# A change to a kernel

A Trainium2 kernel in raw Bass. Each change is traced through the code before it is run; then its result is given, and at the end why.

## The inputs

From the reference program:

~~~python
D_MODEL = 1024
BATCH = 1
SEQ = 256
DEPTH = 1
GRID_W = 64
CTX_LEN = 256
D_MIX = D_MODEL
GLA_WIDTH = D_MIX // 2
GLA_HEADS = 4
GLA_DV = GLA_WIDTH // GLA_HEADS
GLA_DK = GLA_DV // 2
GLA_QK = GLA_HEADS * GLA_DK
GATE_RANK = 16
GATE_NORMALIZER = 16.0
CHUNK = 64
CONV_WIDTH = D_MIX - GLA_WIDTH
CONV_K = 3
N_EXPERTS = 32
TOP_K = 4
D_FF = D_MODEL
SWIGLU_LIMIT = 7.0
SWIGLU_ALPHA = 1.702
MOE_BLOCK = 256
EPS = 1e-6
Q_END = GLA_QK
K_END = Q_END + GLA_QK
V_END = K_END + GLA_WIDTH
R_END = V_END + GLA_WIDTH
AF_END = R_END + GATE_RANK
AB_END = AF_END + GATE_RANK
B_END = AB_END + CONV_WIDTH
C_END = B_END + CONV_WIDTH
PROJ_WIDTH = C_END + CONV_WIDTH
PROJ_SPLITS = (Q_END, K_END, V_END, R_END, AF_END, AB_END, B_END, C_END)
kernel_name = 'hybrid_gla_shortconv_moe_dit'
_drawn_inputs = setup_inputs
def setup_inputs(seed: int = 0) -> dict:
    key = jax.random.key(seed)
    ks = jax.random.split(key, 23)
    def nrm(k, shape, scale):
        return jax.random.normal(k, shape, jnp.float32) * scale
    return {
        'x': nrm(ks[0], (BATCH, SEQ, D_MODEL), 1.0),
        'c': nrm(ks[1], (BATCH, D_MODEL), 1.0),
        'ctx': nrm(ks[2], (BATCH, CTX_LEN, D_MODEL), 1.0),
        'c_ctx': nrm(ks[3], (D_MODEL,), 1.0),
        'w_ada': nrm(ks[4], (DEPTH, D_MODEL, 6 * D_MODEL), D_MODEL ** -0.5),
        'b_ada': nrm(ks[5], (DEPTH, 6 * D_MODEL), 0.01),
        'norm1_w': 1.0 + nrm(ks[6], (DEPTH, D_MODEL), 0.02),
        'w_in': nrm(ks[7], (DEPTH, D_MODEL, PROJ_WIDTH), D_MODEL ** -0.5),
        'a_up_f': nrm(ks[8], (DEPTH, GATE_RANK, GLA_QK), GATE_RANK ** -0.5),
        'a_bias_f': nrm(ks[9], (DEPTH, GLA_QK), 0.5),
        'a_up_b': nrm(ks[10], (DEPTH, GATE_RANK, GLA_QK), GATE_RANK ** -0.5),
        'a_bias_b': nrm(ks[11], (DEPTH, GLA_QK), 0.5),
        'gla_norm_w': 1.0 + nrm(ks[12], (DEPTH, GLA_DV), 0.02),
        'conv_w': nrm(ks[13], (DEPTH, CONV_K, CONV_WIDTH), CONV_K ** -0.5),
        'w_out': nrm(ks[14], (DEPTH, D_MIX, D_MODEL), D_MIX ** -0.5),
        'norm2_w': 1.0 + nrm(ks[15], (DEPTH, D_MODEL), 0.02),
        'router_w': nrm(ks[16], (DEPTH, D_MODEL, N_EXPERTS), D_MODEL ** -0.5),
        'router_b': nrm(ks[17], (DEPTH, N_EXPERTS), 0.01),
        'w_gu': nrm(ks[18], (DEPTH, N_EXPERTS, D_MODEL, 2 * D_FF), D_MODEL ** -0.5),
        'b_gu': nrm(ks[19], (DEPTH, N_EXPERTS, 2 * D_FF), 0.01),
        'w_dn': nrm(ks[20], (DEPTH, N_EXPERTS, D_FF, D_MODEL), D_FF ** -0.5),
        'b_dn': nrm(ks[21], (DEPTH, N_EXPERTS, D_MODEL), 0.01),
        'final_norm_w': 1.0 + nrm(ks[22], (D_MODEL,), 0.02),
    }
def setup_inputs(seed=0):
    import zlib
    import numpy as np
    out = dict(_drawn_inputs(seed))
    spreads = {}
    factors = {'gla_norm_w': 10.329,
     'router_b': 11.22,
     'b_gu': 8.0,
     'b_dn': 29.017,
     'final_norm_w': 24.199,
     'norm2_w': 2.675}
    for name, (base, spread) in spreads.items():
        noise = np.random.default_rng([zlib.crc32(name.encode()), seed]).standard_normal(out[name].shape)
        drawn = base * np.exp(spread * noise) if base else spread * noise
        out[name] = jnp.asarray(drawn.astype(out[name].dtype))
    for name, factor in factors.items():
        out[name] = (out[name] * factor).astype(out[name].dtype)
    return out
~~~

## The kernel

This version passes the check below. Parts that the changes do not touch are left out, as marked.

~~~python
from contextlib import ExitStack
import concourse.bass as bass
from concourse import mybir
F32 = mybir.dt.float32
F32R = mybir.dt.float32r
BF16 = mybir.dt.bfloat16
I32 = mybir.dt.int32
U32 = mybir.dt.uint32
ALU = mybir.AluOpType
ACT = mybir.ActivationFunctionType
AX = mybir.AxisListType
P = 128
D = 1024
KC = D // P
NT = 512
SEQ = 256
GRID_W = 64
HEADS, DK, DV = 4, 64, 128
QK = HEADS * DK
GLA_W = HEADS * DV
CONV_W = D - GLA_W
RANK = 16
CH = 64
NCH = SEQ // CH
E = 32
TOPK = 4
FF = D
LIMIT, ALPHA, EPS = 7.0, 1.702, 1e-6
GATE_NORM = 16.0
# ... lines 30 to 33 left out
TOK = 64
ITEMS = E + (SEQ * TOPK - E) // TOK
GROUP = 4
GROUPS = -(-ITEMS // GROUP)
ICOLS = GROUPS * GROUP + 1
SLOTS = 6
GU, DN = 4, 2
SPLIT = 6
PIECE = SPLIT // 2
HI_BUFS = 3
WHOLE = KC - SPLIT
HEAD_TILES = ([("ada", NT * n) for n in range(5)]
# ... lines 46 to 49 left out
NHEAD = len(HEAD_TILES)
FIRST_SLOT = (-NHEAD) % SLOTS
def head_slot(t):
    return (t + FIRST_SLOT) % SLOTS
def head_nth(t):
    return sum(head_slot(u) == head_slot(t) for u in range(t))
LAST_JOB = ([f"ada{a}" for a in range(5)] + ["qk3", "v3", "r1", "c1", "x1", "b1"]
            + [f"ada{a}" for a in range(5, 10)] + ["wo01", "wo11", "ada10", "ada11"])
HEAD_USES = [sum(head_slot(t) == j for t in range(NHEAD)) for j in range(SLOTS)]
JOBS = {}
BANK_USES = [0] * 8
def add_job(name, bank):
    JOBS[name] = (bank, BANK_USES[bank])
    BANK_USES[bank] += 1
def plan_jobs():
# ... lines 65 to 67 left out
    def job(name, banks):
        n = turn.get(banks, 0)
        turn[banks] = n + 1
        add_job(name, banks[n % len(banks)])
# ... lines 72 to 75 left out
        for half in range(2):
# ... lines 77 to 94 left out
        for half in range(2):
# ... lines 96 to 110 left out
    job("ada9", (1, 0))
    for half in range(2):
        for t in range(2):
            job(f"wo{half}{t}", (4, 5, 6))
    for t in range(10, 12):
        job(f"ada{t}", (1, 0))
    for t in range(2):
        for half in range(2):
            job(f"h2T{t}{half}", (2, 3))
    job("logits", (7,))
    job("rank", (0,))
    job("turn", (1,))
    job("start", (7,))
    job("items", (2,))
    job("bias0", (3,))
    job("bias1", (4,))
def hybrid_layer(nc, x, c, ctx_tok, c_ctx, w_ada, b_ada, norm1_w, w_in, a_up_f, a_bias_f, a_up_b, a_bias_b,
                 gla_norm_w, conv_w, w_out, norm2_w, router_w, router_b, w_gu, b_gu, w_dn, b_dn,
                 final_norm_w, out):
    plan_jobs()
    with ExitStack() as stack:
        base = (nc.sbuf_base + 63) // 64 * 64
        cursor = [base]
        def at(name, shape, dt=F32, offset=None):
            n = 4
            for s in shape[1:]:
                n *= s
            if dt == BF16:
                n //= 2
            n = (n + 31) // 32 * 32
            o = cursor[0] if offset is None else offset
            if offset is None:
                cursor[0] += n
            return nc.alloc_sbuf_tensor_at(name, shape, dt, offset=o)
        ring = at("ring", [P, SLOTS, KC, NT])
        ring_lo = [at(f"ring_lo{j}", [P, KC, NT], F32R, offset=base + 4 * KC * NT * j) for j in range(SLOTS)]
        hn2_at = cursor[0]
# ... lines 148 to 152 left out
        bias_items = at("bias_items", [P, 16, ICOLS])
        item_pos = at("item_pos", [P, 2, ICOLS])
        item_w = at("item_w", [P, 2, ICOLS])
        ident = at("ident", [P, P])
        slot_no = at("slot_no", [P, 2, TOK])
        ones = at("ones", [P, P])
        fold = at("fold", [P, TOK])
        table = at("table", [1, ICOLS + 1], I32)
        eps_col = at("eps_col", [P, 1])
        one_col = at("one_col", [P, 1])
        loop_at = cursor[0]
        xs = at("xs", [P, KC, 2 * TOK], F32R)
        gu_rows = at("gu_rows", [P, GU * NT])
        act_st = at("act_st", [P, KC, 2 * TOK], F32R)
        parts_at = cursor[0]
        hn2_parts = at("hn2_parts", [P, 2, 3, D], BF16)
        w_hi = at("w_hi", [P, HI_BUFS, 2, PIECE, NT], F32R)
        ident_bf = at("ident_bf", [P, P], BF16)
        y_hi = at("y_hi", [P, D], F32R)
        y_lo = at("y_lo", [P, D], F32R)
        pick = at("pick", [P, 2, 2 * TOK], BF16)
        pick_w = at("pick_w", [P, 2, 2 * TOK])
        put = at("put", [P, SEQ], F32R)
        slot_w = at("slot_w", [P, 1])
        gu_b = at("gu_b", [P, 2, 4, TOK])
        gu_c = at("gu_c", [P, 2, 4, TOK])
        sig = at("sig", [P, 2, 2, TOK])
        gated = at("gated", [P, 2, 2, TOK])
        act_full = at("act_full", [P, 2, 2, TOK])
        assert cursor[0] <= nc.sbuf_usable_end, (cursor[0], nc.sbuf_usable_end)
        cursor[0] = loop_at
        hnT_at = cursor[0]
        hnT = at("hnT", [P, 2, KC, SEQ])
        st_at = cursor[0]
        assert parts_at == st_at
        states = at("states", [P, 4, NCH, DV])
        mod = at("mod", [P, 2, D])
        resid = at("resid", [P, 2, D], offset=cursor[0])
        g1_bc = at("g1_bc", [P, D])
        norm_bc = at("norm_bc", [P, D])
        bias_at = cursor[0]
        ada_bias = at("ada_bias", [P, 2, NT])
        v_at = cursor[0]
        v_rows = at("v_rows", [P, 4, GLA_W])
        k_ctx = at("k_ctx", [P, 2, QK])
        yT = at("yT", [P, KC, SEQ])
        gate_at = cursor[0]
        aT = at("aT", [2 * RANK, 2 * SEQ])
        up_blk = at("up_blk", [2 * RANK, 2 * QK])
        a_bias = at("a_bias", [P, 2 * QK])
        la_at = cursor[0]
        la = at("la", [P, 4, 2 * QK])
        cmix_at = cursor[0]
        c_mix = at("c_mix", [P, KC, 2, 64])
        call_at = cursor[0]
# ... lines 208 to 217 left out
        sums = at("sums", [P, 16])
        rstd = at("rstd", [P, 16])
        decay = at("decay", [P, 4, 2 * NCH])
        assert cursor[0] <= nc.sbuf_usable_end, (cursor[0], nc.sbuf_usable_end)
        x_mix = at("x_mix", [P, 4, D], offset=hn2_at)
        k_end = at("k_end", [P, 4, 2, QK], offset=hn2_at)
        ada_bias4 = at("ada_bias4", [P, 4, NT], offset=v_at)
        r_rows = at("r_rows", [P, 2, GLA_W], offset=h1_at)
        qk_rows = at("qk_rows", [P, 2, 2 * QK], offset=h1_at + 4096)
        q_dec = at("q_dec", [P, 4, SEQ], offset=la_at)
        k_inv = at("k_inv", [P, 4, SEQ], offset=la_at + 4096)
        scores = at("scores", [P, 2, HEADS, 2, CH], offset=cmix_at)
        conv_u = at("conv_u", [P, 4, SEQ], offset=hnT_at + 8192)
        conv_y = at("conv_y", [P, 4, SEQ], offset=hnT_at + 12288)
        o_rows = at("o_rows", [P, 2, GLA_W], offset=hnT_at + 8192)
        o_sq = at("o_sq", [P, 2, GLA_W], offset=hnT_at + 12288)
        keep = at("keep", [P, HEADS, 2, CH], offset=gate_at)
        scaled = at("scaled", [P, GLA_W], offset=gate_at + 2048)
        h2T = at("h2T", [P, KC, SEQ], offset=hnT_at)
        bgu_rows = at("bgu_rows", [E, 2 * FF], offset=hnT_at + 8192)
        bdn_rows = at("bdn_rows", [E, D], offset=hnT_at + 4096)
        r_w = at("r_w", [P, KC, E], offset=cmix_at)
        rt_at = cmix_at + 1024
        r_b = at("r_b", [P, E], offset=rt_at)
        logit = at("logit", [P, 2, E], offset=rt_at + 128)
        top = at("top", [P, 2, 8], offset=rt_at + 384)
        top_i = at("top_i", [P, 2, 8], U32, offset=rt_at + 448)
        top_f = at("top_f", [P, 2, TOPK], offset=rt_at + 512)
        soft = at("soft", [P, 2, TOPK], offset=rt_at + 544)
        soft_s = at("soft_s", [P, 2], offset=rt_at + 576)
        soft_r = at("soft_r", [P, 2], offset=rt_at + 608)
        w_top = at("w_top", [P, 2, TOPK], offset=rt_at + 640)
        sel = at("sel", [P, 2, E], offset=rt_at + 672)
        w_full = at("w_full", [P, 2, E], offset=rt_at + 928)
        pos = at("pos", [P, 2, E], offset=rt_at + 1184)
        e_no = at("e_no", [P, E], offset=rt_at + 1440)
        i_no = at("i_no", [P, ICOLS], offset=rt_at + 1568)
        i_no64 = at("i_no64", [P, ICOLS], offset=rt_at + 1792)
        limits = at("limits", [E, 3], offset=rt_at + 2016)
        more = at("more", [E, 3], offset=rt_at + 2048)
# ... lines 258 to 264 left out
        routeT = at("routeT", [E, 2, SEQ], offset=call_at + 2048)
# ... lines 266 to 270 left out
        bank = [stack.enter_context(nc.psum_tensor(f"bank{b}", [P, NT], F32)) for b in range(8)]
        acc = bank[0:4]
# ... lines 273 to 275 left out
        def sem(name):
            return stack.enter_context(nc.semaphore(name))
        def sems(name, n):
            return [sem(f"{name}{i}") for i in range(n)]
# ... lines 280 to 282 left out
        read = sems("bank_read", 8)
# ... lines 284 to 286 left out
        l_xres, l_norm2, l_router, l_bgu, l_bdn, l_fin, stored = (
            sem(n) for n in ("load_xres", "load_norm2", "load_router", "load_bgu", "load_bdn", "load_fin", "stored"))
        pool_step = sem("pool_step")
        step, at_step = [0], {}
        c_sigd, c_silud, c_ready = sem("c_sigmoid"), sem("c_silu"), sem("c_cols")
        ada_used = sem("ada_bias_used")
        mod_ready = sem("mod_ready")
        sq_done, rs_sqrt, rs_done, hn_step, hn_ready = (
            sem(n) for n in ("squares", "roots", "rstd_ready", "hn_scaled", "hn_ready"))
        z_step, e_step, ln_step, la_ready = (sem(n) for n in ("z_step", "exp_step", "ln_step", "la_ready"))
        k_ready, bx, qd_ready = sem("k_end_ready"), sem("b_exp"), sem("qk_decayed")
        conv_step, yconv, st_step, sc_zero = (
            sem(n) for n in ("conv_step", "y_conv", "state_step", "scores_zeroed"))
        o_step, o_sum, o_root, r_sig, r_silu, y_ready = (
            sem(n) for n in ("o_step", "o_sum", "o_root", "r_sigmoid", "r_silu", "y_rows"))
        h1_ready, h_sq, h_root, h_step, hn2_ready = (
            sem(n) for n in ("h1_ready", "h_sq", "h_root", "h_step", "hn2_ready"))
        rt, rt_exp, rt_sel, rt_pos, rt_own, rt_T, tab_ready, it_ready = (
            sem(n) for n in ("route_step", "route_exp", "selected", "positions", "owners", "routeT_ready",
                             "table_ready", "items_ready"))
        part_a, part_r, part_b, part_c = sem("part_0"), sem("part_0_rest"), sem("part_1"), sem("part_2")
        acc_open = sem("acc_open")
        hi_done, lo_done = sem("w_hi_done"), sem("w_lo_done")
        rows_out, folded = sem("gu_rows_out"), sem("folded")
        biased, gate_c, up_c, sig_done, gated_s, actf, acth, act_ready = (
            sem(n) for n in ("gu_biased", "gate_clamped", "up_clamped", "sigmoid", "gated", "act_full",
                                  "act_hi", "act_ready"))
        scattered, turned, put_ready, slot_w_ready = (
            sem(n) for n in ("scattered", "pick_turned", "put_ready", "slot_w_ready"))
        pick_ready, pickw_ready = sem("pick_ready"), sem("pick_w_ready")
        gathered, xs_hi_s, xs_ready = sem("gathered"), sem("xs_hi_ready"), sem("xs_ready")
        yhi_s, ylo_s = sems("y_hi_ready", 2), sems("y_lo_ready", 2)
        f_step, f_sq, f_root = sem("final_step"), sem("final_sq"), sem("final_root")
        def await_bank(eng, name):
            b, n = JOBS[name]
            if n:
                eng.wait_ge(read[b], n)
            return bank[b]
        def await_job(eng, name):
            b, n = JOBS[name]
            eng.wait_ge(full[b], n + 1)
            return bank[b]
        def after_job(eng, name):
            b, n = JOBS[name]
            eng.wait_ge(full[b], n + 1)
        def filled(ins, name):
            ins.then_inc(full[JOBS[name][0]], 1)
        def was_read(ins, name):
            ins.then_inc(read[JOBS[name][0]], 1)
        def after_read(eng, name):
            b, n = JOBS[name]
            eng.wait_ge(read[b], n + 1)
        def tok(g):
            return lambda k: hnT[:, g // 2, k, (g % 2) * P:(g % 2 + 1) * P]
        block = stack.enter_context(nc.Block())
        @block.sync
        def _(sp):
            source = {"ada": w_ada[0], "in": w_in[0], "out": w_out[0]}
            sp.dma_start(c_rows[0:KC, :], c[0].rearrange("(k p) -> k p", p=P)).then_inc(l_c, 16)
            sp.dma_start(c_rows[KC:2 * KC, :], c_ctx.rearrange("(k p) -> k p", p=P)).then_inc(l_c, 16)
            for t, (what, col) in enumerate(HEAD_TILES):
                j, n = head_slot(t), head_nth(t)
                if n:
                    after_job(sp, LAST_JOB[t - SLOTS])
                sp.dma_start(ring[:, j], source[what].rearrange("(k p) n -> p k n", p=P)[:, :, col:col + NT])\
                    .then_inc(landed[j], 16)
                if t in (1, 2):
                    half, src = t - 1, (x, ctx_tok)[t - 1]
                    sp.dma_start(x_mix[half * 64:half * 64 + 64], src[0].rearrange("(m p) n -> p m n", p=64))\
                        .then_inc(l_x, 16)
            for j in range(SLOTS):
                after_job(sp, LAST_JOB[NHEAD - SLOTS + j])
                w, col = (w_gu, NT * j) if j < GU else (w_dn, NT * (j - GU))
                sp.dma_start(ring[:, j], w[0, 0].rearrange("(k p) n -> p k n", p=P)[:, :, col:col + NT])\
                    .then_inc(landed[j], 16)
            sp.wait_ge(tab_ready, 1)
            n_items = sp.value_load(table[0:1, ICOLS:ICOLS + 1], min_val=1, max_val=ITEMS)
            with sp.Fori(0, GROUPS) as g:
                with sp.If(g * GROUP + 1 < n_items):
                    with sp.Fori(0, GROUP) as r:
                        i = sp.snap(g * GROUP + r + 1)
                        with sp.If(i < n_items):
                            e = sp.value_load(table[0:1, bass.ds(i, 1)], min_val=0, max_val=E - 1)
                            for j in range(SLOTS):
                                w = w_gu if j < GU else w_dn
                                col = NT * (j if j < GU else j - GU)
                                sp.wait_ge(used[j], i + 1)
                                sp.dma_start(ring[:, j], w[0][bass.ds(e, 1)].rearrange("e (k p) n -> p (e k) n", p=P)
                                             [:, :, col:col + NT]).then_inc(landed[j], 16)
            for j in range(SLOTS):
                sp.wait_ge(used[j], n_items + 1)
            sp.dma_start(fin_n[:, :], final_norm_w.partition_broadcast(P)).then_inc(l_fin, 16)
            for t in range(2):
                sp.wait_ge(f_step, 10 + 2 * t)
                sp.dma_start(out[0, t * P:(t + 1) * P, :], fin_y[:, t, :]).then_inc(stored, 16)
            sp.wait_ge(stored, 32)
        @block.gpsimd
        def _(pool):
            def made(ins, name=None):
                step[0] += 1
                ins.then_inc(pool_step, 1)
                pool.wait_ge(pool_step, step[0])
                if name:
                    at_step[name] = step[0]
            def select(view, op, base_, pattern, mult, fill):
                return pool.affine_select(out=view, in_=view, compare_op=op, fill=fill, base=base_,
                                          pattern=pattern, channel_multiplier=mult)
# ... lines 394 to 442 left out
            for t in range(6, 12):
# ... lines 444 to 446 left out
                if t == 8:
                    pool.wait_ge(y_ready, 2)
                    pool.dma_start(h1[:, :, :], x[0].rearrange("(t p) n -> p t n", p=P)).then_inc(l_xres, 16)
                    after_job(pool, "yT1")
                    pool.dma_start(bgu_rows[:, :], b_gu[0]).then_inc(l_bgu, 16)
            pool.wait_ge(ada_used, 10)
            pool.dma_start(r_w[:, :, :], router_w[0].rearrange("(k p) e -> p k e", p=P)).then_inc(l_router, 16)
            pool.dma_start(r_b[:, :], router_b[0].partition_broadcast(P)).then_inc(l_router, 16)
            exact = dict(allow_small_or_imprecise_dtypes=True)
            made(pool.iota(e_no[:, :], pattern=[[1, E]], base=0, channel_multiplier=0, **exact))
            made(pool.iota(i_no[:, :], pattern=[[1, ICOLS]], base=0, channel_multiplier=0, **exact))
            made(pool.iota(i_no64[:, :], pattern=[[TOK, ICOLS]], base=0, channel_multiplier=0, **exact))
            made(pool.iota(limits[:, :], pattern=[[TOK, 3]], base=TOK, channel_multiplier=0, **exact))
            made(pool.iota(e_col[:, :], pattern=[[0, 1]], base=0, channel_multiplier=1, **exact))
            made(pool.memset(below[:, :], 1.0))
            made(pool.memset(tri[:, :], 1.0))
            made(select(below[:, :], ALU.is_gt, 0, [[1, E]], -1, 0.0))
            made(select(tri[:, :], ALU.is_ge, 0, [[1, P]], -1, 0.0), "tables")
            after_job(pool, "logits")
            pool.dma_start(bdn_rows[:, :], b_dn[0]).then_inc(l_bdn, 16)
        @block.scalar
        def _(act):
            def copy(o, i):
                return act.activation(o, i, ACT.Copy)
            act.wait_ge(l_c, 32)
            act.activation(c_sig[:, :], c_rows[:, :], ACT.Sigmoid).then_inc(c_sigd, 1)
            act.wait_ge(l_x, 32)
            for m in range(4):
                act.activation(hnT[:, 0, 4 * (m % 2):4 * (m % 2) + 4, :], x_mix[:, m, :].rearrange("p (a b) -> p a b", a=4),
                               ACT.Square, accum_out=sums[:, m:m + 1]).then_inc(sq_done, 1)
                act.wait_ge(sq_done, m + 1)
            act.wait_ge(pool_step, at_step["ident"])
            act.activation(rstd[:, 0:4], sums[:, 0:4], ACT.Sqrt, bias=eps_col[:, 0:1], scale=1.0 / D)\
                .then_inc(rs_sqrt, 1)
            for m in range(4):
                for half in range(2):
                    ps = await_job(act, f"hnT{m}{half}")
                    src = ps[:, :].rearrange("p (k s t) -> p s k t", k=4, s=2)
                    for s in range(2):
                        ins = copy(hnT[:, s, 4 * half:4 * half + 4, m * 64:(m + 1) * 64], src[:, s])
                        if s:
                            was_read(ins, f"hnT{m}{half}")
            ps = await_job(act, "aa")
            was_read(copy(aT[:, :], ps[0:2 * RANK, :]), "aa")
            for g in range(4):
                ps = await_job(act, f"qk{g}")
                if g < 2:
                    was_read(copy(qk_rows[:, g, :], ps[:, :]), f"qk{g}")
# ... lines 495 to 499 left out
            for g in range(4):
                act.wait_ge(e_step, g + 1)
                act.activation(la[:, g, :], la[:, g, :], ACT.Ln, bias=one_col[:, 0:1]).then_inc(ln_step, 1)
            for g in range(4):
                ps = await_job(act, f"v{g}")
                was_read(copy(v_rows[:, g, :], ps[:, :]), f"v{g}")
            for g in range(4):
                ps = await_job(act, f"kp{g}")
                was_read(act.activation(k_end[:, g], ps[:, :].rearrange("p (d n) -> p d n", d=2), ACT.Exp), f"kp{g}")
            ps = await_job(act, "dec")
            was_read(act.activation(decay[:, :, :].rearrange("p d (g h) -> p d g h", g=4), ps[:, 0:32].rearrange("p (g dp h) -> p dp g h", g=4, dp=4),
                                    ACT.Exp), "dec")
            for t in range(2):
                ps = await_job(act, f"bT{t}")
                src = ps[:, :].rearrange("p (d t) -> p d t", d=4)
                if t == 0:
# ... lines 516 to 518 left out
            for t in range(2):
                ps = await_job(act, f"r{t}")
                was_read(copy(r_rows[:, t, :], ps[:, :]), f"r{t}")
            for half in range(2):
                ps = await_job(act, f"c{half}")
                was_read(copy(conv_u[:, 2 * half:2 * half + 2, :], ps[:, :].rearrange("p (f t) -> p f t", f=2)),
                         f"c{half}")
            for t in range(2):
                ps = await_job(act, f"oi{t}")
                if t == 0:
                    act.wait_ge(yconv, 2)
# ... lines 530 to 533 left out
            for t in range(2):
                act.activation(o_sq[:, t, :], r_rows[:, t, :], ACT.Sigmoid).then_inc(r_sig, 1)
            for t in range(2):
                ps = await_job(act, f"yT{t}")
                was_read(copy(yT[:, 0:4, t * P:(t + 1) * P], ps[:, :].rearrange("p (f t) -> p f t", f=4)), f"yT{t}")
            for t in range(2):
                act.wait_ge(h1_ready, 4)
                act.activation(hn2[:, t, :], h1[:, t, :], ACT.Square, accum_out=sums[:, 12 + t:13 + t])\
                    .then_inc(h_sq, 1)
            act.wait_ge(h_sq, 2)
            act.activation(rstd[:, 12:14], sums[:, 12:14], ACT.Sqrt, bias=eps_col[:, 0:1], scale=1.0 / D)\
                .then_inc(h_root, 1)
            for t in range(2):
                act.wait_ge(hn2_ready, t + 1)
                copy(hn2_parts[:, t, 0, :], hn2[:, t, :]).then_inc(part_a, 1)
                for half in range(2):
                    ps = await_job(act, f"h2T{t}{half}")
                    was_read(copy(h2T[:, 4 * half:4 * half + 4, t * P:(t + 1) * P],
                                  ps[:, :].rearrange("p (k t) -> p k t", k=4)), f"h2T{t}{half}")
            act.wait_ge(rt, 3)
            act.activation(soft[:, :, :], soft[:, :, :], ACT.Exp).then_inc(rt_exp, 1)
            for t in range(2):
                act.wait_ge(part_r, t + 1)
                copy(hn2_parts[:, t, 1, :], resid[:, t, :]).then_inc(part_b, 1)
            def biases_out(half):
                ps = await_job(act, f"bias{half}")
                was_read(copy(bias_items[:, 8 * half:8 * half + 8, :],
                              ps[:, 0:8 * ICOLS].rearrange("p (f i) -> p f i", f=8)), f"bias{half}")
            def xs_first():
                copy(xs[:, :, 0:TOK], gather_ps[:, :].rearrange("p (k m) -> p k m", k=KC)).then_inc(xs_hi_s, 1)
            def y_first(h):
                act.activation(y_hi[:, h * NT:(h + 1) * NT], mm[h][:, :], ACT.Copy, scale=slot_w[:, 0:1])\
                    .then_inc(yhi_s[h], 1)
            biases_out(0)
            act.wait_ge(gathered, 1)
            xs_first()
            biases_out(1)
            act.activation(sig[:, 0], gu_c[:, 0, 0:2, :], ACT.Sigmoid, scale=ALPHA)
            act.wait_ge(tab_ready, 1)
            n_items = act.value_load(table[0:1, ICOLS:ICOLS + 1], min_val=1, max_val=ITEMS)
            with act.Fori(0, GROUPS) as g:
                with act.If(g * GROUP < n_items):
                    with act.Fori(0, GROUP) as r:
                        i = act.snap(g * GROUP + r)
                        with act.If(i < n_items):
                            i4 = act.snap(i * GU)
                            def halve(j):
                                act.wait_ge(landed[j], 16 * (i + HEAD_USES[j] + 1))
                                b = (j - HI_BUFS) % SLOTS
                                act.wait_ge(used[b], i + (2 if j >= HI_BUFS else 1))
                                for p in range(2):
                                    k = WHOLE + p * PIECE
                                    copy(w_hi[:, j % HI_BUFS, p], ring[:, j, k:k + PIECE, :]).then_inc(hi_done, 1)
                            def rows(j):
                                act.wait_ge(used[j], i + 2)
                                copy(gu_rows[:, j * NT:(j + 1) * NT], mm[j % 2][:, :]).then_inc(rows_out, 1)
                            def sigmoid(j):
                                act.wait_ge(gate_c, i4 + j + 1)
                                act.activation(sig[:, j % 2], gu_c[:, j % 2, 0:2, :], ACT.Sigmoid, scale=ALPHA)\
                                    .then_inc(sig_done, 1)
# ... lines 594 to 608 left out
                            act.wait_ge(turned, i + 1)
                            copy(put[:, :], gather_ps[:, 0:SEQ]).then_inc(put_ready, 1)
                            copy(slot_w[:, :], gather_ps[:, SEQ:SEQ + 1]).then_inc(slot_w_ready, 1)
                            sigmoid(2)
                            halve(5)
# ... lines 614 to 621 left out
            y_first(1)
            act.activation(rstd_f[:, 0:2], eps_col[:, 0:1].broadcast_to([P, 2]), ACT.Sqrt).then_inc(f_sq, 1)
            act.wait_ge(f_sq, 1)
            for t in range(2):
# ... lines 626 to 632 left out
        def _(dve):
            dve.wait_ge(c_sigd, 1)
            dve.tensor_tensor(c_rows[:, :], c_rows[:, :], c_sig[:, :], ALU.mult).then_inc(c_silud, 1)
            ps = await_job(dve, "cT")
            dve.tensor_copy(c_mix[:, :, :, :], ps[:, 0:2 * KC].rearrange("p (s k) -> p k s", s=2)
                            .unsqueeze(3).broadcast_to([P, KC, 2, 64])).then_inc(c_ready, 1)
            was_read(dve.tensor_copy(c_all[:, :, :], ps[:, 0:KC].unsqueeze(2).broadcast_to([P, KC, P])), "cT")
            def landed_bias(t):
                if t < 4:
                    dve.wait_ge(l_bias4, 16)
                    return ada_bias4[:, t, :]
                dve.wait_ge(l_bias[t % 2], 16 * (t // 2 - 1))
                return ada_bias[:, t % 2, :]
            def ada_add(t, dst):
                ps = await_job(dve, f"ada{t}")
                was_read(dve.tensor_tensor(dst, ps[:, :], landed_bias(t), ALU.add), f"ada{t}")
                after_read(dve, f"ada{t}")
                dve.engine_nop().then_inc(ada_used, 1)
            def ada_scale(t, dst, cols):
                ps = await_job(dve, f"ada{t}")
                was_read(dve.scalar_tensor_tensor(out=dst, in0=ps[:, :], scalar=1.0, in1=landed_bias(t),
                                                  op0=ALU.add, op1=ALU.add), f"ada{t}")
                after_read(dve, f"ada{t}")
                ins = dve.tensor_tensor(dst, dst, norm_bc[:, cols], ALU.mult)
                ins.then_inc(ada_used, 1)
# ... lines 658 to 673 left out
            def zrow(g):
                return k_end[:, g].rearrange("p d n -> p (d n)")
            dve.wait_ge(l_abias, 32)
            for g in range(4):
                ps = await_job(dve, f"z{g}")
                was_read(dve.tensor_tensor(zrow(g), ps[:, :], a_bias[:, :], ALU.add), f"z{g}")
                after_read(dve, f"z{g}")
# ... lines 681 to 694 left out
            for t in range(2):
                ps = await_job(dve, f"qkT{t}")
                after_read(dve, f"bT{t}")
                dve.wait_ge(bx, t + 1)
# ... lines 699 to 710 left out
            for half in range(2):
                ps = await_job(dve, f"x{half}")
                after_read(dve, f"c{half}")
                u = conv_u[:, 2 * half:2 * half + 2, :]
# ... lines 715 to 730 left out
            for half in range(2):
                ps = await_job(dve, f"b{half}")
                was_read(dve.tensor_tensor(yT[:, 4 + 2 * half:6 + 2 * half, :],
                                           ps[:, :].rearrange("p (f t) -> p f t", f=2),
# ... lines 735 to 738 left out
            for s in range(7):
                for dp in range(4):
                    fwd = dp < 2
                    name = f"kvf{s}" if fwd else f"kvb{s}"
                    ps = await_job(dve, name)
                    kv = ps[:, dp % 2 * DV:(dp % 2 + 1) * DV]
                    if s < 4:
# ... lines 746 to 769 left out
            for t in range(2):
                for odd, name in enumerate((f"sce{t}", f"sco{t}")):
                    ps = await_job(dve, name)
                    was_read(dve.copy_predicated(
                        scores[:, t, odd:HEADS:2].rearrange("p h d t -> p h (d t)"),
# ... lines 775 to 777 left out
            for t in range(2):
                after_read(dve, f"oi{t}")
                for odd, name in enumerate((f"oe{t}", f"oo{t}")):
                    ps = await_job(dve, name)
                    dst = o_rows[:, t, :].rearrange("p (h v) -> p h v", h=HEADS)[:, odd:HEADS:2, :]
                    was_read(dve.tensor_tensor(dst, ps[:, 0:2 * DV].rearrange("p (h v) -> p h v", h=2), dst, ALU.add),
# ... lines 784 to 814 left out
            for half in range(2):
                cols = slice(half * NT, (half + 1) * NT)
                for t in range(2):
                    n = 2 * half + t
                    ps = await_job(dve, f"wo{half}{t}")
                    if n:
                        dve.wait_ge(h1_ready, n)
# ... lines 822 to 833 left out
            for t in range(2):
                dve.wait_ge(part_a, t + 1)
                dve.tensor_tensor(resid[:, t, :], hn2[:, t, :], hn2_parts[:, t, 0, :], ALU.subtract)\
                    .then_inc(part_r, 1)
            dve.tensor_copy(ident_bf[:, :], ident[:, :]).then_inc(part_r, 1)
            ada_add(10, g2_bc[:, 0:NT])
            ada_add(11, g2_bc[:, NT:2 * NT])
            dve.wait_ge(l_router, 32)
            ps = await_job(dve, "logits")
            was_read(dve.tensor_tensor(logit[:, :, :], ps[:, 0:2 * E].rearrange("p (t e) -> p t e", t=2),
                                       r_b[:, :].unsqueeze(1).broadcast_to([P, 2, E]), ALU.add), "logits")
# ... lines 845 to 876 left out
            dve.tensor_reduce(w_full[:, :, :], hot_w[:, :, :, :].rearrange("p t j e -> p t e j"), AX.X, ALU.add)\
                .then_inc(rt_pos, 1)
            ps = await_job(dve, "rank")
            dve.wait_ge(rt_sel, 1)
            dve.tensor_tensor(pos[:, :, :], ps[:, 0:2 * E].rearrange("p (t e) -> p t e", t=2), sel[:, :, :], ALU.mult)\
# ... lines 882 to 886 left out
            was_read(dve.tensor_scalar(tiles_e[:, :], tiles_e[:, :], 1.0, None, ALU.add), "rank")
            ps = await_job(dve, "start")
            after_read(dve, "rank")
            dve.tensor_copy(begin_e[:, 0:1], ps[0:E, 0:1]).then_inc(rt_own, 1)
            dve.tensor_tensor(begin_e[:, 1:2], ps[0:E, 0:1], tiles_e[:, :], ALU.add).then_inc(rt_own, 1)
            dve.tensor_scalar(begin_e[:, 2:3], ps[0:E, 0:1], float(TOK), None, ALU.mult).then_inc(rt_own, 1)
            dve.tensor_copy(table[0:1, ICOLS:ICOLS + 1], ps[0:1, 1:2]).then_inc(rt_own, 1)
            dve.wait_ge(rt_own, 4)
            dve.tensor_scalar(own[:, :], i_no[0:E, :], begin_e[:, 0:1], None, ALU.is_ge).then_inc(rt_own, 1)
            dve.wait_ge(rt_own, 5)
            dve.scalar_tensor_tensor(out=own[:, :], in0=i_no[0:E, :], scalar=begin_e[:, 1:2], in1=own[:, :],
                                     op0=ALU.is_lt, op1=ALU.mult).then_inc(rt_own, 1)
            ps = await_job(dve, "turn")
            dve.tensor_scalar(routeT[:, 0, :], ps[0:E, 0:SEQ], begin_e[:, 2:3], None, ALU.add).then_inc(rt_T, 1)
            was_read(dve.tensor_copy(routeT[:, 1, :], ps[0:E, SEQ:2 * SEQ]), "turn")
            for t in range(2):
                dve.wait_ge(part_b, t + 1)
                dve.tensor_tensor(hn2_parts[:, t, 2, :], resid[:, t, :], hn2_parts[:, t, 1, :], ALU.subtract)\
                    .then_inc(part_c, 1)
            ps = await_job(dve, "items")
            dve.tensor_copy(table[0:1, 0:ICOLS], ps[0:1, 4 * ICOLS:5 * ICOLS]).then_inc(tab_ready, 1)
            dve.tensor_tensor(item_pos[:, :, :], ps[:, 0:2 * ICOLS].rearrange("p (t i) -> p t i", t=2),
                              i_no64[:, :].unsqueeze(1).broadcast_to([P, 2, ICOLS]), ALU.subtract)\
                .then_inc(it_ready, 1)
            was_read(dve.tensor_copy(item_w[:, :, :], ps[:, 2 * ICOLS:4 * ICOLS].rearrange("p (t i) -> p t i", t=2)),
                     "items")
            dve.wait_ge(it_ready, 1)
            after_read(dve, "items")
            def make_picks(i):
                for t in range(2):
                    col = item_pos[:, t, bass.ds(i, 1)]
                    dve.tensor_scalar(pick[:, t, :], slot_no[:, :, :].rearrange("p a b -> p (a b)"), col, None,
                                      ALU.is_equal).then_inc(pick_ready, 1)
                    dve.tensor_scalar(pick_w[:, t, :], slot_no[:, :, :].rearrange("p a b -> p (a b)"), col,
                                      item_w[:, t, bass.ds(i, 1)], ALU.is_equal, ALU.mult).then_inc(pickw_ready, 1)
            dve.memset(gu_c[:, 0], 0.0)
            dve.memset(slot_w[:, :], 0.0).then_inc(slot_w_ready, 1)
            dve.memset(put[:, :].bitcast(F32), 0.0).then_inc(put_ready, 1)
            make_picks(0)
            def xs_second():
                dve.tensor_tensor(xs[:, :, TOK:2 * TOK], gather_ps[:, :].rearrange("p (k m) -> p k m", k=KC),
                                  xs[:, :, 0:TOK].bitcast(F32), ALU.subtract).then_inc(xs_ready, 1)
            def y_second(h):
                cols = slice(h * NT, (h + 1) * NT)
                dve.scalar_tensor_tensor(out=y_lo[:, cols], in0=mm[h][:, :], scalar=slot_w[:, 0:1],
                                         in1=y_hi[:, cols].bitcast(F32), op0=ALU.mult, op1=ALU.subtract)\
                    .then_inc(ylo_s[h], 1)
            dve.wait_ge(xs_hi_s, 1)
            xs_second()
            dve.wait_ge(tab_ready, 1)
            n_items = dve.value_load(table[0:1, ICOLS:ICOLS + 1], min_val=1, max_val=ITEMS)
            with dve.Fori(0, GROUPS) as g:
                with dve.If(g * GROUP < n_items):
                    with dve.Fori(0, GROUP) as r:
                        i = dve.snap(g * GROUP + r)
                        with dve.If(i < n_items):
                            i4 = dve.snap(i * GU)
                            i12 = dve.snap(i * 2 * SLOTS)
                            def rest(j, pieces=range(2)):
                                for p in pieces:
                                    k = WHOLE + p * PIECE
                                    dve.wait_ge(hi_done, i12 + 2 * j + p + 1)
                                    dve.tensor_tensor(ring_lo[j][:, k:k + PIECE, :], ring[:, j, k:k + PIECE, :],
                                                      w_hi[:, j % HI_BUFS, p].bitcast(F32), ALU.subtract).then_inc(lo_done, 1)
                            def clamp(j):
                                dve.wait_ge(folded, i4 + j + 1)
                                b = gu_b[:, j % 2]
                                dve.tensor_tensor(b, fold_ps[:, (j % 2) * 256:(j % 2) * 256 + 256]
                                                  .rearrange("p (f t) -> p f t", f=4),
                                                  bias_items[:, 4 * j:4 * j + 4, bass.ds(i, 1)].broadcast_to([P, 4, TOK]),
                                                  ALU.add).then_inc(biased, 1)
                                dve.wait_ge(biased, i4 + j + 1)
                                dve.tensor_scalar(gu_c[:, j % 2, 0:2, :], b[:, 0:2, :], LIMIT, None, ALU.min)\
                                    .then_inc(gate_c, 1)
                                dve.tensor_scalar(gu_c[:, j % 2, 2:4, :], b[:, 2:4, :], LIMIT, -LIMIT, ALU.min, ALU.max)\
                                    .then_inc(up_c, 1)
# ... lines 963 to 1023 left out
        def _(pe):
            def tile_landed(t):
                pe.wait_ge(landed[head_slot(t)], 16 * (head_nth(t) + 1))
            def product(ps, lhs, t, cols=slice(0, NT)):
                for k in range(KC):
                    ins = pe.matmul(ps, lhs(k), ring[:, head_slot(t), k, cols], start=(k == 0), stop=(k == KC - 1))
                return ins
# ... lines 1031 to 1036 left out
            def ada(a, lhs):
                t = HEAD_TILES.index(("ada", NT * a))
                tile_landed(t)
                ps = await_bank(pe, f"ada{a}")
                filled(product(ps[:, :], lhs, t), f"ada{a}")
# ... lines 1042 to 1207 left out
            pe.wait_ge(l_router, 32)
            ps = await_bank(pe, "logits")
            for t in range(2):
                for k in range(KC):
# ... lines 1212 to 1242 left out
            def gather():
                for k in range(KC):
                    for t in range(2):
                        for part in range(3):
                            ins = pe.matmul(gather_ps[:, k * TOK:(k + 1) * TOK], hn2_parts[:, t, part, k * P:(k + 1) * P],
                                            pick[:, t, 0:TOK], start=(t == 0 and part == 0),
                                            stop=(t == 1 and part == 2))
                ins.then_inc(gathered, 1)
            def scatter(last):
                for t in range(2):
                    for h in range(2):
                        for n, src in enumerate((y_hi, y_lo)):
                            ins = pe.matmul(acc[2 * t + h][:, :], put[:, t * P:(t + 1) * P],
                                            src[:, h * NT:(h + 1) * NT], start=False, stop=(last and n == 1),
                                            skip_group_check=True)
                    if last:
                        ins.then_inc(scattered, 1)
            def biases(half):
                ps = await_bank(pe, f"bias{half}")
                for n in range(8):
                    j, part = (8 * half + n) // 4, (8 * half + n) % 4
                    first = 2 * P * (2 * j + part % 2) + part // 2
                    ins = pe.matmul(ps[:, n * ICOLS:(n + 1) * ICOLS], bgu_rows[:, first:first + 2 * P - 1:2], own[:, :],
                                    start=True, stop=True)
                filled(ins, f"bias{half}")
            for j in range(SLOTS):
                pe.nop().then_inc(used[j], 1)
            pe.wait_ge(l_bgu, 16)
            biases(0)
            pe.wait_ge(pick_ready, 2)
            pe.wait_ge(part_c, 2)
            pe.wait_ge(part_r, 3)
            gather()
            biases(1)
            pe.wait_ge(l_bdn, 16)
            for name in ("rank", "turn", "items", "bias0", "ada10", "ada11"):
                after_read(pe, name)
            for t in range(2):
                for h in range(2):
                    ins = pe.matmul(acc[2 * t + h][:, :], routeT[:, 1, t * P:(t + 1) * P],
                                    bdn_rows[:, h * NT:(h + 1) * NT], start=True, stop=False, skip_group_check=True)
            ins.then_inc(acc_open, 1)
            pe.wait_ge(tab_ready, 1)
            after_read(pe, "bias1")
            n_items = pe.value_load(table[0:1, ICOLS:ICOLS + 1], min_val=1, max_val=ITEMS)
            with pe.Fori(0, GROUPS) as g:
                with pe.If(g * GROUP < n_items):
                    with pe.Fori(0, GROUP) as r:
                        i = pe.snap(g * GROUP + r)
                        with pe.If(i < n_items):
                            i4 = pe.snap(i * GU)
                            i12 = pe.snap(i * 2 * SLOTS)
                            def whole(j, lhs, chunks):
                                for k in chunks:
                                    pe.matmul(mm[j % 2][:, :], lhs[:, k, :].bitcast(F32), ring[:, j, k, :],
                                              start=(k == 0), stop=False)
                            def split(j, lhs):
                                for p in range(2):
                                    pe.wait_ge(lo_done, i12 + 2 * j + p + 1)
                                    if j == 4:
                                        pe.wait_ge(act_ready, i4 + 3 + p)
                                    for s in range(PIECE):
                                        k = WHOLE + p * PIECE + s
                                        for n, half in enumerate((w_hi[:, j % HI_BUFS, p, s, :], ring_lo[j][:, k, :])):
                                            ins = pe.matmul(mm[j % 2][:, :], lhs[:, k, :], half,
                                                            start=False, stop=(k == KC - 1 and n == 1))
                                ins.then_inc(used[j], 1)
                            def gate_up(j):
                                pe.wait_ge(landed[j], 16 * (i + HEAD_USES[j] + 1))
                                if j < 2:
                                    pe.wait_ge(ylo_s[j], i + 1)
                                else:
                                    pe.wait_ge(rows_out, i4 + j - 1)
                                whole(j, xs, range(WHOLE))
                                split(j, xs)
                            def fold_rows(j):
                                pe.wait_ge(rows_out, i4 + j + 1)
                                if j:
                                    pe.wait_ge(biased, i4 + j)
                                for part in range(4):
                                    first = 2 * P * (2 * j + part % 2) + part // 2
                                    col = (j % 2) * 256 + part * TOK
                                    ins = pe.matmul(fold_ps[:, col:col + TOK], gu_rows[:, first:first + 2 * P - 1:2],
                                                    fold[:, :], start=True, stop=True)
                                ins.then_inc(folded, 1)
# ... lines 1328 to 1332 left out
                            fold_rows(1)
                            pe.wait_ge(put_ready, i + 1)
                            pe.wait_ge(ylo_s[0], i + 1)
                            pe.wait_ge(ylo_s[1], i + 1)
# ... lines 1337 to 1346 left out
                            fold_rows(2)
                            gate_up(3)
                            pe.wait_ge(landed[4], 16 * (i + HEAD_USES[4] + 1))
                            pe.wait_ge(act_ready, i4 + 1)
                            whole(4, act_st, (0,))
                            fold_rows(3)
                            whole(4, act_st, range(1, WHOLE))
                            pe.wait_ge(pick_ready, 2 * i + 4)
                            pe.wait_ge(put_ready, i + 2)
                            pe.wait_ge(slot_w_ready, i + 2)
                            gather()
                            split(4, act_st)
                            pe.wait_ge(landed[5], 16 * (i + HEAD_USES[5] + 1))
                            whole(5, act_st, range(WHOLE))
                            split(5, act_st)
            pe.wait_ge(put_ready, n_items + 1)
            pe.wait_ge(ylo_s[0], n_items + 1)
            pe.wait_ge(ylo_s[1], n_items + 1)
            scatter(True)
_INS = ['x', 'c', 'ctx', 'c_ctx', 'w_ada', 'b_ada', 'norm1_w', 'w_in', 'a_up_f', 'a_bias_f', 'a_up_b', 'a_bias_b',
        'gla_norm_w', 'conv_w', 'w_out', 'norm2_w', 'router_w', 'router_b', 'w_gu', 'b_gu', 'w_dn', 'b_dn',
        'final_norm_w']
_OUTS = [((1, 256, 1024), 'float32')]
def kernel(**inputs):
    import numpy as _np
    import concourse.bacc as _bacc
    from concourse import mybir as _mybir
    from concourse.bass_utils import run_bass_kernel_spmd as _run
    nc = _bacc.Bacc("TRN2", target_bir_lowering=False, num_devices=1)
    arrays, args = {}, []
    for name in _INS:
        a = _np.ascontiguousarray(inputs[name])
        arrays[f"in_{name}_dram"] = a
        args.append(nc.dram_tensor(f"in_{name}_dram", a.shape, _mybir.dt.from_np(a.dtype), kind="ExternalInput").ap())
    for i, (shape, dtype) in enumerate(_OUTS):
        dt = _mybir.dt.from_np(_np.dtype(dtype))
        args.append(nc.dram_tensor(f"out_{i}_dram", shape, dt, kind="ExternalOutput").ap())
# ... lines 1384 to 1388 left out
~~~

## The check

Each version is built for the chip and then run in the instruction-level simulator with its race detector on. The run must end, and the outputs must be finite and agree with the reference within bounds. A version can fail by a data race, a semaphore race, a deadlock, NaN or inf, wrong values, a read of memory that it has not written, or a refusal by the build. The simulator fills memory that was never written with NaN and refuses most reads of bytes that still belong to an earlier tile.

## Change 1, to the kernel above

~~~diff
--- before.py
+++ after.py
@@ -123,7 +123,7 @@
     job("start", (7,))
     job("items", (2,))
     job("bias0", (3,))
-    job("bias1", (4,))
+    job("bias1", (6,))
 def hybrid_layer(nc, x, c, ctx_tok, c_ctx, w_ada, b_ada, norm1_w, w_in, a_up_f, a_bias_f, a_up_b, a_bias_b,
                  gla_norm_w, conv_w, w_out, norm2_w, router_w, router_b, w_gu, b_gu, w_dn, b_dn,
                  final_norm_w, out):
@@ -178,8 +178,11 @@
         gu_c = at("gu_c", [P, 2, 4, TOK])
         sig = at("sig", [P, 2, 2, TOK])
         gated = at("gated", [P, 2, 2, TOK])
+        act_at = cursor[0]
         act_full = at("act_full", [P, 2, 2, TOK])
+        zeros = at("zeros", [P, P], BF16, offset=act_at)
         assert cursor[0] <= nc.sbuf_usable_end, (cursor[0], nc.sbuf_usable_end)
+        loop_end = cursor[0]
         cursor[0] = loop_at
         hnT_at = cursor[0]
         hnT = at("hnT", [P, 2, KC, SEQ])
@@ -235,7 +238,8 @@
         scaled = at("scaled", [P, GLA_W], offset=gate_at + 2048)
         h2T = at("h2T", [P, KC, SEQ], offset=hnT_at)
         bgu_rows = at("bgu_rows", [E, 2 * FF], offset=hnT_at + 8192)
-        bdn_rows = at("bdn_rows", [E, D], offset=hnT_at + 4096)
+        bdn_rows = at("bdn_rows", [E, D], offset=hn2_at)
+        assert call_at + 2048 >= loop_end
         r_w = at("r_w", [P, KC, E], offset=cmix_at)
         rt_at = cmix_at + 1024
         r_b = at("r_b", [P, E], offset=rt_at)
@@ -305,7 +309,6 @@
             sem(n) for n in ("route_step", "route_exp", "selected", "positions", "owners", "routeT_ready",
                              "table_ready", "items_ready"))
         part_a, part_r, part_b, part_c = sem("part_0"), sem("part_0_rest"), sem("part_1"), sem("part_2")
-        acc_open = sem("acc_open")
         hi_done, lo_done = sem("w_hi_done"), sem("w_lo_done")
         rows_out, folded = sem("gu_rows_out"), sem("folded")
         biased, gate_c, up_c, sig_done, gated_s, actf, acth, act_ready = (
@@ -462,7 +465,8 @@
             made(pool.memset(tri[:, :], 1.0))
             made(select(below[:, :], ALU.is_gt, 0, [[1, E]], -1, 0.0))
             made(select(tri[:, :], ALU.is_ge, 0, [[1, P]], -1, 0.0), "tables")
-            after_job(pool, "logits")
+            after_job(pool, "h2T11")
+            pool.wait_ge(part_r, 2)
             pool.dma_start(bdn_rows[:, :], b_dn[0]).then_inc(l_bdn, 16)
         @block.scalar
         def _(act):
@@ -555,20 +559,16 @@
             for t in range(2):
                 act.wait_ge(part_r, t + 1)
                 copy(hn2_parts[:, t, 1, :], resid[:, t, :]).then_inc(part_b, 1)
-            def biases_out(half):
-                ps = await_job(act, f"bias{half}")
-                was_read(copy(bias_items[:, 8 * half:8 * half + 8, :],
-                              ps[:, 0:8 * ICOLS].rearrange("p (f i) -> p f i", f=8)), f"bias{half}")
             def xs_first():
                 copy(xs[:, :, 0:TOK], gather_ps[:, :].rearrange("p (k m) -> p k m", k=KC)).then_inc(xs_hi_s, 1)
             def y_first(h):
                 act.activation(y_hi[:, h * NT:(h + 1) * NT], mm[h][:, :], ACT.Copy, scale=slot_w[:, 0:1])\
                     .then_inc(yhi_s[h], 1)
-            biases_out(0)
+            act.activation(sums[:, 0:1], eps_col[:, 0:1], ACT.Sigmoid)
+            ps = await_job(act, "bias0")
+            was_read(copy(bias_items[:, 0:8, :], ps[:, 0:8 * ICOLS].rearrange("p (f i) -> p f i", f=8)), "bias0")
             act.wait_ge(gathered, 1)
             xs_first()
-            biases_out(1)
-            act.activation(sig[:, 0], gu_c[:, 0, 0:2, :], ACT.Sigmoid, scale=ALPHA)
             act.wait_ge(tab_ready, 1)
             n_items = act.value_load(table[0:1, ICOLS:ICOLS + 1], min_val=1, max_val=ITEMS)
             with act.Fori(0, GROUPS) as g:
@@ -921,6 +921,7 @@
                                       item_w[:, t, bass.ds(i, 1)], ALU.is_equal, ALU.mult).then_inc(pickw_ready, 1)
             dve.memset(gu_c[:, 0], 0.0)
             dve.memset(slot_w[:, :], 0.0).then_inc(slot_w_ready, 1)
+            dve.memset(zeros[:, :], 0.0)
             dve.memset(put[:, :].bitcast(F32), 0.0).then_inc(put_ready, 1)
             make_picks(0)
             def xs_second():
@@ -933,6 +934,9 @@
                     .then_inc(ylo_s[h], 1)
             dve.wait_ge(xs_hi_s, 1)
             xs_second()
+            ps = await_job(dve, "bias1")
+            was_read(dve.tensor_copy(bias_items[:, 8:16, :], ps[:, 0:8 * ICOLS].rearrange("p (f i) -> p f i", f=8)),
+                     "bias1")
             dve.wait_ge(tab_ready, 1)
             n_items = dve.value_load(table[0:1, ICOLS:ICOLS + 1], min_val=1, max_val=ITEMS)
             with dve.Fori(0, GROUPS) as g:
@@ -1274,14 +1278,13 @@
             pe.wait_ge(part_r, 3)
             gather()
             biases(1)
-            pe.wait_ge(l_bdn, 16)
+            pe.wait_ge(put_ready, 1)
             for name in ("rank", "turn", "items", "bias0", "ada10", "ada11"):
                 after_read(pe, name)
-            for t in range(2):
-                for h in range(2):
-                    ins = pe.matmul(acc[2 * t + h][:, :], routeT[:, 1, t * P:(t + 1) * P],
-                                    bdn_rows[:, h * NT:(h + 1) * NT], start=True, stop=False, skip_group_check=True)
-            ins.then_inc(acc_open, 1)
+            for b in range(4):
+                for n in range(0, NT, P):
+                    pe.matmul(acc[b][:, n:n + P], zeros[:, :], ident_bf[:, :], start=True, stop=False,
+                              skip_group_check=True)
             pe.wait_ge(tab_ready, 1)
             after_read(pe, "bias1")
             n_items = pe.value_load(table[0:1, ICOLS:ICOLS + 1], min_val=1, max_val=ITEMS)
@@ -1359,6 +1362,11 @@
                             pe.wait_ge(landed[5], 16 * (i + HEAD_USES[5] + 1))
                             whole(5, act_st, range(WHOLE))
                             split(5, act_st)
+            pe.wait_ge(l_bdn, 16)
+            for t in range(2):
+                for h in range(2):
+                    pe.matmul(acc[2 * t + h][:, :], routeT[:, 1, t * P:(t + 1) * P], bdn_rows[:, h * NT:(h + 1) * NT],
+                              start=False, stop=False, skip_group_check=True)
             pe.wait_ge(put_ready, n_items + 1)
             pe.wait_ge(ylo_s[0], n_items + 1)
             pe.wait_ge(ylo_s[1], n_items + 1)
~~~

### Trace

1. Hunks in order.
- `plan_jobs`: `bias1` goes from bank 4 to bank 6.
- SBUF: `zeros` ([128,128] bf16, 256 B) shares the start of `act_full`; `loop_end` is recorded.
- `bdn_rows` goes from `hnT_at + 4096` to `hn2_at`; `assert call_at + 2048 >= loop_end` is new.
- Semaphore `acc_open` is gone.
- Pool: the `b_dn` DMA waits for `h2T11` and `part_r` 2 instead of `logits`.
- ACT: `biases_out` becomes an inline bias0 copy; the sigmoid into `sig[:, 0]` becomes one into `sums[:, 0:1]`, earlier.
- DVE: a memset of `zeros`; bias1 is copied to `bias_items[:, 8:16]`.
- PE: before the loop, sixteen zero matmuls open banks 0 to 3; the routeT × bdn_rows product moves after the loop.

2. Does the new assert hold? Loop region, in bytes from `loop_at`: xs 4096, gu_rows 12288, act_st 16384, hn2_parts 28672, w_hi 65536, ident_bf 65792, y_hi 69888, y_lo 73984, pick 74496, pick_w 75520, put 76544, slot_w 76576, gu_b 78624, gu_c 80672, sig 81696, gated 82720, act_full 83744 = `loop_end`.
Head: hnT 16384, states 24576, mod 32768, g1_bc 36864, norm_bc 40960, ada_bias 45056, v_rows 53248, k_ctx 55296, yT 63488, aT 65536, up_blk 67584, a_bias 69632, la 77824, c_mix 81920 = `call_at`. 83968 >= 83744 is true.

3. `routeT` is now read after the loop. It starts at `call_at + 2048` = 83968, past every loop buffer, so no item writes over it. `routeT[:, 1]` is written by the `turn` copy, and PE still executes `after_read(pe, name)` for "turn" before the loop.

4. `bdn_rows` [32, 1024] fp32 takes 4096 B of `hn2[:, 0]` on partitions 0 to 31. Who still reads hn2 when the DMA lands? The transposes into h2T are covered by `after_job(pool, "h2T11")`, the last of the four on PE; the Trainium skill says matmuls complete in program order. ACT's `copy(hn2_parts[:, t, 0, :], hn2[:, t, :])` increments `part_a`, which DVE awaits before its subtraction, and that increments `part_r`. `part_r` 2 therefore covers both t of both readers. The third increment (ident_bf) comes after both. No printed later line reads hn2. The read is behind `pe.wait_ge(l_bdn, 16)`, the full DMA count.

5. Could the final DMA touch bdn_rows or routeT? SP loads `fin_n` once `used[j]` reaches n_items + 1, and the moved matmuls run after that increment. The placement of `fin_n` is left out; a wait on all six ring slots fits a buffer in the ring. `fin_y` is also placed in left-out lines, and the final DVE work on it is not printed either. Nothing printed puts either one on hn2 or routeT.

6. Bank 6. `await_bank(pe, "bias1")` waits for all previous reads of bank 6. The four `wo` jobs turn over banks 4, 5, 6, so the last bank-6 user is a `wo` job, treated by one uniform DVE loop. The old bias1 on bank 4 relied on that same loop's reads of bank 4.
Which of mm, fold_ps and gather_ps is bank 6 is left out. If it were gather_ps, `biases(1)` would overwrite the gather before `xs_second`; if it were an mm bank, ACT's first y read could meet it. Since the `acc` banks are 0 to 3, bank 6 as fold_ps fits the declarations and the first fold write is then behind `after_read(pe, "bias1")`. This is an inference, not a printed line.

7. ACT no longer waits for bias1, and reads mm for the first item with slot_w = 0. Must those banks hold finite data? Bank 4 now holds its last `wo` result rather than bias values; ACT has passed `act.wait_ge(h1_ready, 4)`, so all four `wo` products were complete. Zero times that stays finite.
ACT's early loop writes, y_hi and w_hi, lie at 28672 to 69888; `resid`, one of the old tenants of w_hi's bytes, was finished by `part_c`, which PE awaited before `gather()`, which ACT awaited. `own`, still read by `biases(1)`, meets no printed early write of ACT: sigmoid waits on `gate_c`, which follows `folded`, which follows PE's bias1.

8. bias_items. The DVE clamp reads both halves after `folded`; PE's fold comes after `after_read` of both bias0 and bias1. That orders ACT's half across engines and gives DVE's own copy a semaphore path too. DVE's wait for bias1 comes after `xs_second`; PE issues `biases(1)` directly after `gather()` with no wait on later DVE work, so no cycle arises.

9. `zeros` bytes: `act_full` starts at 82720, that is `call_at + 800` or `rt_at + 3872` (rt_at is 78848). The memset happens before the loop, earlier than act_full was ever written. What lives there? By then DVE has read the `rank`, `start`, `turn` and `items` results, so PE has finished with tri, below, sel, pos and w_full. The only routing buffer PE still needs, apart from routeT and `table`, is `own`, in `biases(0)` and `biases(1)`.
Where `own` sits is left out (lines 258 to 264). Printed offsets stop at `rt_at + 2048`; `own` is 49 columns, 224 B. An `own` overlapping `rt_at + 3872` to 4128 would be a race. The old sigmoid into sig (80672 onward, `rt_at + 1824` onward) was issued only after bias1 was out, which suits an `own` inside sig, away from act_full. Not proved.

10. Order of the `zeros` accesses. The memset precedes the put memset that increments `put_ready`; the skill calls DVE strict FIFO, and PE waits for `put_ready` 1. ident_bf is behind `part_r` 3. Later act_full writes follow `folded`, which PE reaches after the zero matmuls. `zeros` is fully written: 128 bf16 columns on 128 partitions.

11. Do four start=True matmuls in one bank break the accumulator? By the Trainium skill, `first_mm` clears the bits of the whole bank but not the data. After columns 384 to 511 are written, bits are set only there; columns 0 to 383 hold zeros with clear bits. The first scatter, start=False over 512 columns, overwrites the former with x and adds x to zero in the latter: both give x and set the bits. Later scatters add. The bdn product then adds with start=False before `scatter(True)`, so it is counted once. Waits on rank, turn, items, bias0, ada10 and ada11 still precede the first write to banks 0 to 3.

12. Small items. The Sigmoid into `sums[:, 0:1]` reads eps_col, already used by ACT, and `sums` column 0 was last needed for the first root, which DVE awaited through `rs_sqrt` before it raised the `h1_ready` that ACT has since passed. No printed wait uses `acc_open`. The bf16 operands are a matched pair, with a [128,128] fp32 output within one bank.

13. Weighing: no fault follows from printed lines. The riskiest new access is the early `zeros` memset against `own`, whose place is unseen; its use by PE is closed by `pe.wait_ge(put_ready, 1)`. Next is bank 6. The forecast is a pass; a failure would most likely be a data race at one of those two places.

Verdict before the run: it passes the check (chance of passing: 80 in 100).

### Result

The version passed the check.

## Why change 1 passed

A near version read memory that it had not written, or went out of bounds:

~~~text
RuntimeError: Attempt to read data for sbuf tensor zeros_80 (id: 37) accessed memory that's potentially conflicting with
  - put_79 (line 144, 
~~~

From that version to this one:

~~~diff
--- before.py
+++ after.py
@@ -124,5 +124,5 @@
     job("items", (2,))
     job("bias0", (3,))
-    job("bias1", (4,))
+    job("bias1", (6,))
 def hybrid_layer(nc, x, c, ctx_tok, c_ctx, w_ada, b_ada, norm1_w, w_in, a_up_f, a_bias_f, a_up_b, a_bias_b,
                  gla_norm_w, conv_w, w_out, norm2_w, router_w, router_b, w_gu, b_gu, w_dn, b_dn,
@@ -173,7 +173,5 @@
         pick = at("pick", [P, 2, 2 * TOK], BF16)
         pick_w = at("pick_w", [P, 2, 2 * TOK])
-        put_at = cursor[0]
         put = at("put", [P, SEQ], F32R)
-        zeros = at("zeros", [P, P], BF16, offset=put_at)
         slot_w = at("slot_w", [P, 1])
         gu_b = at("gu_b", [P, 2, 4, TOK])
@@ -181,5 +179,7 @@
         sig = at("sig", [P, 2, 2, TOK])
         gated = at("gated", [P, 2, 2, TOK])
+        act_at = cursor[0]
         act_full = at("act_full", [P, 2, 2, TOK])
+        zeros = at("zeros", [P, P], BF16, offset=act_at)
         assert cursor[0] <= nc.sbuf_usable_end, (cursor[0], nc.sbuf_usable_end)
         loop_end = cursor[0]
@@ -922,4 +922,5 @@
             dve.memset(gu_c[:, 0], 0.0)
             dve.memset(slot_w[:, :], 0.0).then_inc(slot_w_ready, 1)
+            dve.memset(zeros[:, :], 0.0)
             dve.memset(put[:, :].bitcast(F32), 0.0).then_inc(put_ready, 1)
             make_picks(0)
~~~

The easiest place to break is the new PE read of `zeros[:, :]`: the buffer shares bytes with a tensor of another name, `act_full`. Three things keep it right. `dve.memset(zeros[:, :], 0.0)` writes all 256 bytes per partition under the name that is read. It stands before the put memset that raises `put_ready`, and PE runs `pe.wait_ge(put_ready, 1)` before the sixteen matmuls. `act_full` takes the bytes over only after `folded`, which PE reaches after those matmuls.

The near version placed `zeros` with `offset=put_at` and had no memset of its own. The bytes were filled by `dve.memset(put[:, :].bitcast(F32), 0.0)`, so their last writer was `put`. The message names exactly that pair: a read for `zeros_80` touching memory conflicting with `put_79`. The reading instruction is not shown; it is likely the first zero matmul.

The deciding rule comes from the message and the check's text: most reads, this one included, are refused when the bytes still belong to another tensor, even if their values would be right. Zero in fp32 is also zero in bf16, so that refusal concerns ownership. On a chip, not run.

The trace in hindsight. The forecast was right. Step 10 decided it: the `zeros` memset precedes the put memset, PE waits for `put_ready`, and `act_full` comes later. It did not name the ownership rule that stopped the near version. No step's conclusion is false, but in step 11 "the former" and "the latter" are swapped against the order of its own sentence: the first scatter overwrites columns 0 to 383, whose bits are clear, and adds in columns 384 to 511, whose bits are set.

Step 9 left the place of `own` open and step 6 guessed bank 6 as `fold_ps`; step 7 took bank 4 as an mm bank. Steps 4 and 5 rest on unseen placements of `hn2`, `fin_n` and `fin_y`. The pass shows no conflict there in the simulator, but does not confirm the guessed places and settles nothing for the chip.

To carry over. When a new buffer borrows another tensor's bytes, check that they are written under the new name before the first read, and that the lender writes again only after the last read; for most reads, correct values left by the lender do not satisfy this checker.
